# A change to a kernel

A Trainium2 kernel in Tile. Each change is traced through the code before it is run; then its result is given, and at the end why.

## The inputs

From the reference program:

~~~python
D_MODEL = 2048
BATCH = 1
SEQ = 256
DEPTH = 1
DEC_BATCH = 8
DEC_SEQ = 4
PAST_LEN = 2048
PAGE_SIZE = 128
N_META = 16
MIX_WIDTH = D_MODEL
RWKV_WIDTH = MIX_WIDTH // 2
RWKV_HEAD = 64
RWKV_HEADS = RWKV_WIDTH // RWKV_HEAD
DECAY_LORA = 64
AAA_LORA = 64
GATE_LORA = 160
RWKV_COLS = 3 * RWKV_WIDTH + DECAY_LORA + AAA_LORA + GATE_LORA
RET_WIDTH = MIX_WIDTH - RWKV_WIDTH
RET_HEADS = 4
RET_HEAD = RET_WIDTH // RET_HEADS
RET_COLS = 4 * RET_WIDTH
IN_COLS = RWKV_COLS + RET_COLS
RET_CHUNK = 128
D_FF = -(-8 * D_MODEL // (3 * 256)) * 256
RMS_EPS = 1e-6
RWKV_GN_EPS = 64e-5
RET_GN_EPS = 1e-6
ROPE_BASE = 10000.0
kernel_name = 'hybrid_rwkv7_retention_decode_step'
F32 = jnp.float32
_drawn_inputs = setup_inputs
def setup_inputs(seed: int = 0) -> dict:
    key = jax.random.key(seed)
    ks = jax.random.split(key, 32)
    n = lambda i, shape: jax.random.normal(ks[i], shape, F32)
    L = DEPTH
    return {
        'x_prompt': n(0, (BATCH, SEQ, D_MODEL)),
        'x_sample': n(1, (DEC_BATCH, DEC_SEQ, D_MODEL)),
        'state_shift': n(2, (L, DEC_BATCH, RWKV_COLS)),
        'state_rwkv': n(3, (L, DEC_BATCH, RWKV_HEADS, RWKV_HEAD, RWKV_HEAD)),
        'state_ret': 0.5 * n(4, (L, DEC_BATCH, RET_HEADS, RET_HEAD, RET_HEAD)),
        'meta_tokens': n(5, (N_META, D_MODEL)),
        'norm_mix': 1.0 + 0.05 * n(6, (L, D_MODEL)),
        'w_in': n(7, (L, D_MODEL, IN_COLS)) * D_MODEL ** -0.5,
        'rwkv_mu': jax.random.uniform(ks[8], (L, RWKV_COLS), F32),
        'rwkv_w0': jax.random.uniform(ks[9], (L, RWKV_WIDTH), F32, -6.0, -1.0),
        'rwkv_w2': n(10, (L, DECAY_LORA, RWKV_WIDTH)) * 0.1 * DECAY_LORA ** -0.5,
        'rwkv_a0': 0.1 * n(11, (L, RWKV_WIDTH)),
        'rwkv_a2': n(12, (L, AAA_LORA, RWKV_WIDTH)) * 0.5 * AAA_LORA ** -0.5,
        'rwkv_g2': n(13, (L, GATE_LORA, RWKV_WIDTH)) * GATE_LORA ** -0.5,
        'rwkv_kk': 0.85 + 0.05 * n(14, (L, RWKV_WIDTH)),
        'rwkv_ka': 1.0 + 0.05 * n(15, (L, RWKV_WIDTH)),
        'rwkv_rk': 0.1 * n(16, (L, RWKV_HEADS, RWKV_HEAD)),
        'rwkv_ln_w': 1.0 + 0.05 * n(17, (L, RWKV_WIDTH)),
        'rwkv_ln_b': 0.02 * n(18, (L, RWKV_WIDTH)),
        'w_out': n(19, (L, MIX_WIDTH, D_MODEL)) * 0.5 * MIX_WIDTH ** -0.5,
        'norm_ffn': 1.0 + 0.05 * n(20, (L, D_MODEL)),
        'w_gate': n(21, (L, D_MODEL, D_FF)) * D_MODEL ** -0.5,
        'w_up': n(22, (L, D_MODEL, D_FF)) * D_MODEL ** -0.5,
        'w_down': n(23, (L, D_FF, D_MODEL)) * D_FF ** -0.5,
        'norm_final': 1.0 + 0.05 * n(24, (D_MODEL,)),
    }
def setup_inputs(seed=0):
    import zlib
    import numpy as np
    out = dict(_drawn_inputs(seed))
    spreads = {}
    factors = {'rwkv_w2': 8.0, 'rwkv_ln_w': 5.871, 'rwkv_ln_b': 8.0}
    for name, (base, spread) in spreads.items():
        noise = np.random.default_rng([zlib.crc32(name.encode()), seed]).standard_normal(out[name].shape)
        drawn = base * np.exp(spread * noise) if base else spread * noise
        out[name] = __import__('jax').numpy.asarray(drawn.astype(out[name].dtype))
    for name, factor in factors.items():
        out[name] = (out[name] * factor).astype(out[name].dtype)
    return out
~~~

## The kernel

This version passes the check below. Parts that the changes do not touch are left out, as marked.

~~~python
import math
import numpy as np
import concourse.bass as bass
import concourse.tile as tile
from concourse import mybir
F32 = mybir.dt.float32
F32R = mybir.dt.float32r
I32 = mybir.dt.int32
AF = mybir.ActivationFunctionType
ALU = mybir.AluOpType
AX = mybir.AxisListType
P = 128
D = 2048
KT = D // P
SEQ = 256
META = 16
NB = 8
NS = 4
T = META + SEQ + NB * NS
TO = SEQ + NB * NS
NP = META + SEQ
TP = NP + NB * (NS + 1)
RW = 1024
RCOLS = 3 * RW + 64 + 64 + 160
NPAIR = 8
RH = 4
RD = 256
# ... lines 28 to 31 left out
RMS_EPS = 1e-6
GN_EPS = 64e-5
EXPH = math.exp(-0.5)
UB = [0, 16, 80, 144, 208]
NU = 5
ACC = 2
# ... lines 38 to 41 left out
WCOLS = 1024
# ... lines 43 to 67 left out
ROOM = 33000
def zcols():
    lora = 3 * RW
# ... lines 71 to 85 left out
def sequence():
    seq = [("in", i) for i in range(3)]
    for what in ORDER.split():
        h = int(what[1])
        at, n = {"p": (3 + 3 * h, 3), "r": (27 + 6 * h, 6), "g": (51 + 2 * h, 2)}[what[0]]
# ... lines 91 to 108 left out
def constants():
# ... lines 110 to 139 left out
    tt = np.arange(32) % 4
# ... lines 141 to 163 left out
    gam4 = [float(np.exp(f(lg[h] * f(4.0)))) for h in range(RH)]
    return c, rm, cs, gam4
def pack(x_prompt, x_sample, state_shift, state_rwkv, state_ret, meta_tokens, norm_mix, w_in,
# ... lines 167 to 177 left out
    pick = {"in": lambda i: w[:, tiles[i]], "out": lambda half, m: wo[half * RW:(half + 1) * RW, cols(m)],
# ... lines 179 to 182 left out
    big = np.zeros((P, -(-total // WCOLS) * WCOLS), np.float32)
    at = 0
    mats = {}
    for key, k in steps():
# ... lines 187 to 220 left out
    c, rm, cs, _ = constants()
    out["cst"], out["rmask"], out["cs"] = c, rm, ca(cs)
    return out
OUTS = {"y": (P, KT, TO), "sh": (P, 27, 9), "rwp": (NPAIR, P, 64), "rws": (NPAIR, P, NB, 64),
# ... lines 225 to 248 left out
class Timed:
    def __init__(self, plan, eng, name):
        self._plan, self._eng, self._name = plan, eng, name
    def __getattr__(self, what):
        f = getattr(self._eng, what)
        def call(*a, **k):
            self._plan.book(self._name, what, a, k)
# ... lines 256 to 347 stand in the diff
    def note(self, ap, size, count):
        self.index[ap.name] = len(self.spans)
        self.spans.append([size, count, count])
    def use(self, x, count):
        i = self.index.get(getattr(x, "name", None))
        if i is not None:
            self.spans[i][2] = count
    def place(self, limit):
        for slack in (40, 20, 10, 5, 0):
            best = None
            for key in (lambda n, a, b: (-n, a), lambda n, a, b: (-n * (b - a), a), lambda n, a, b: (a - b, -n),
                        lambda n, a, b: (a, -n), lambda n, a, b: (-n // 256, a - b)):
                size, places = self.pack(key, slack)
                if best is None or size < best[0]:
                    best = size, places
            if best[0] <= limit:
                break
        self.size, self.places = best
        assert self.size <= limit, self.size
    def pack(self, key, slack):
        done, places = [], [0] * len(self.spans)
        for i in sorted(range(len(self.spans)), key=lambda i: key(*self.spans[i])):
# ... lines 370 to 372 left out
            at = 0
            for o, n, c, d in sorted(x for x in done if x[2] <= b and a <= x[3]):
                if o - at >= size:
                    break
                at = max(at, o + n)
            places[i] = at
            done.append((at, size, a, b))
        return max(o + n for o, n, _, _ in done), places
    def take(self, size):
        i = self.taken
        assert self.spans[i][0] == size
        self.taken += 1
        return self.places[i]
class Job:
    def __init__(self, key, xs, post, cols=(0, T), need=None, ready=None, prep=None):
# ... lines 388 to 394 stand in the diff
        self.cp = pool("const", 1)
        self.wp = pool("weights", 1)
# ... lines 397 to 422 stand in the diff
            self.rooms[dt].note(ap, size, self.plan.count)
            return ap
        o = self.rooms[dt].take(size)
        flat = self.arena[dt][:shape[0], o:o + size]
        if len(shape) > 2:
            names = "abcde"[:len(shape) - 1]
            flat = flat.rearrange(f"p ({' '.join(names)}) -> p {' '.join(names)}", **dict(zip(names, shape[1:])))
        return flat
# ... lines 431 to 435 left out
    def cv(self, name, w, p0=0, p1=P):
        return self.cst[p0:p1, CV[name]:CV[name] + w]
    def load(self, part=1):
        n = WCOLS // part
        i, o = divmod(self.loaded, WCOLS)
        if o == 0:
# ... lines 442 to 458 stand in the diff
        accs = {}
        for key, k in steps():
            j = jobs[key]
            K, m = extent(key)
            n = j.cols[1] - j.cols[0]
            if k == 0:
                while self.live == ACC or j.need is not None and not j.need():
# ... lines 466 to 469 left out
                if at:
                    accs[key] = self.t([P, 512], "acc", pool=self.ap_)
                    self.live += 1
                else:
                    accs[key] = self.first = self.ps()
            acc = accs[key]
            o = at % 512
            if o == 0:
                starting = self.converted < KT
                self.convert(k + 1)
# ... lines 480 to 487 stand in the diff
            self.pe.matmul(acc[:m, :n], hi[:, o:o + m], xl, start=False, stop=False)
            self.pe.matmul(acc[:m, :n], lo[:, o:o + m], xh, start=False, stop=k == K - 1)
            at += m
            if k == K - 1:
                del accs[key]
                self.plan.add(self.evacuate(j, acc), 0, self.plan.clock["PE"] + 250)
            yield True
    def evacuate(self, j, acc):
        if j.ready is not None and j.ready not in self.done:
            n = j.cols[1] - j.cols[0]
            m = extent(j.key)[1]
            raw = self.t([P, n], "raw")
# ... lines 500 to 540 left out
    def start(self):
        I = self.I
# ... lines 543 to 559 left out
        for _ in range(WARM):
# ... lines 561 to 570 left out
    def constants(self):
        I, xr = self.I, self.xr
# ... lines 573 to 576 left out
        self.cst = self.t([P, NCV], "cst", pool=self.cp)
# ... lines 578 to 595 left out
        self.half = self.t([P, 4, 8], "half", pool=self.cp)
# ... lines 597 to 603 left out
    def mixed(self, acc, i, tag, mu, m=P, c0=0):
# ... lines 605 to 626 left out
    def lora_post(self, i):
        act, dve = self.act, self.dve
        def post(acc):
# ... lines 630 to 660 left out
            self.done.add(("lora", i))
        return post
    def lora_weights(self, p, half, z):
# ... lines 664 to 669 stand in the diff
        act.copy(hi, lw)
        yield
        dve.tensor_sub(lo, lw, hi)
        yield
        if half:
            act.copy(hi[64:96, 1, :], lo[64:96, 1, :].bitcast(F32))
        z["lora", half] = hi, lo
    def pair_jobs(self, p):
        z = {}
        def post(name, i):
            def f(acc):
                if name == "k":
                    self.plan.add(self.lora_weights(p, 0, z), 0)
                z[name] = yield from self.mixed(acc, i, "z" + name, ("mu" + name, p), c0=META - 2 if name == "r" else 0)
                if name == "v":
                    self.plan.add(self.pair(p, z), 1 + p)
            return f
        need = lambda: p < AHEAD or ("go", p - AHEAD) in self.done
        return [self.z_job(3 + 3 * p + j, post(n, 3 + 3 * p + j), need if j == 0 else None,
                           c0=META - 2 if n == "r" else 0) for j, n in enumerate("krv")]
    def pair(self, p, z):
        cst, act, dve, pe, pool = self.cv, self.act, self.dve, self.pe, self.pool
# ... lines 692 to 712 stand in the diff
        rkb = self.t([P, P], "rkb")
        dve.tensor_scalar(rkb, blk, self.pv("rk", p), None, op0=ALU.mult)
        yield
        lw = self.t([P, TP], "lw")
        act.activation(lw, pw[:, :TP], AF.Tanh, bias=self.half[:, 0, p:p + 1], scale=0.5)
        ta = self.t([P, TP], "ta")
        act.activation(ta, pa[:, :TP], AF.Tanh, bias=self.half[:, 1, p:p + 1], scale=0.5)
# ... lines 720 to 725 left out
        act.activation(kf, ta, AF.Identity, bias=self.half[:, 3, p:p + 1], scale=self.half[:, 2, p:p + 1])
# ... lines 727 to 732 left out
        ee = self.t([P, TP], "ee")
# ... lines 734 to 736 left out
        act.activation(ee, c, AF.Exp, scale=-1.0)
        dve.tensor_scalar(ta, ta, -0.5, -0.5, op0=ALU.mult, op1=ALU.add)
        yield
        act.activation(dp, dp, AF.Exp)
        rs = yield from self.rsqrt(pn[:, :TP], 1.0, 0.0, floor=1e-24)
        dve.tensor_mul(kk, kk, rs)
        ra = self.t([P, 2, TP], "ra")
        bk = self.t([P, 2, TP], "bk")
        dve.tensor_mul(bk[:, 1, :], kf, ee)
        dve.tensor_mul(ra[:, 1, META:], r[:, META:], dd[:, META:])
# ... lines 747 to 785 stand in the diff
        mar = cst("mar", 2 * P)
        for g in (1, 2), (3, 4), (0,):
            pt = self.ps()
            n = 2 if g[0] else 1
            for j, u in enumerate(g):
                pe.matmul(pt[:, j * 2 * P:(j * 2 + n) * P], bku[:, u],
                          arp[:, u, :n].rearrange("p q h c -> p (q h c)"), start=True, stop=True)
            yield
            m = len(g)
            dve.tensor_mul(sc[:, g[0]:g[-1] + 1, :n].rearrange("p u q h c -> p u (q h c)"),
                           pt[:, :m * n * P].rearrange("p (u c) -> p u c", u=m),
                           mar[:, None, :n * P].to_broadcast([P, m, n * P]))
        yield
        lo, hi = HALF
        for i, h in enumerate(HALF):
            act.copy(mt[h], sc[lo, :, 0, i, :])
# ... lines 802 to 809 stand in the diff
            pool.memset(sv[h, 0, i, :], 0.0)
        yield
        o = self.t([P, TO], "o")
        self.done.add(("mid", p))
# ... lines 814 to 821 stand in the diff
        rkc = self.t([P, TO], "rkc")
        self.dve.tensor_mul(rkc[:, :SEQ], r[:, META:NP], kf[:, META:NP])
        self.dve.tensor_mul(four(rkc[:, SEQ:]), smp(r), smp(kf))
        yield
        pq = self.ps()
        self.pe.matmul(pq[:, :TO], rkb, rkc, start=True, stop=True)
        yield
        bon = self.t([P, TO], "bon")
# ... lines 830 to 836 stand in the diff
        for g in (0, 1), (2, 3, 4):
            pt = self.ps()
            for j, u in enumerate(g):
                pe.transpose(pt[:, j * P:(j + 1) * P], bku[:, u], ident)
            yield
            act.copy(bkt[:, g[0]:g[-1] + 1].rearrange("p u h c -> p u (h c)"),
                     pt[:, :len(g) * P].rearrange("p (u c) -> p u c", c=P))
        pt = self.ps()
        for j, vu in enumerate((v0.rearrange("p q c -> p (q c)"), v[:, UB[1]:UB[3]], v[:, UB[3]:NP])):
            pe.transpose(pt[:, j * P:(j + 1) * P], vu, ident)
        yield
        pt = pt[:, :3 * P].rearrange("p (u h c) -> p u h c", h=2, c=64)
        for h, n, u0 in (hi, 0, 0), (lo, 1, 1):
# ... lines 850 to 856 stand in the diff
        dve.tensor_mul(rb.rearrange("p u q c -> p u (q c)"), mt, cst("m16", 64)[:, None, :].to_broadcast([P, NU, 64]))
        x = self.t([P, NU, 16], "xe")
        pool.tensor_copy(x, cst("i16", 16)[:, None, :].to_broadcast([P, NU, 16]))
        yield
        rr = self.t([P, NU, 16], "rr")
        dve.tensor_reduce(rr, rb.rearrange("p u q c -> p u c q"), axis=AX.X, op=ALU.add)
# ... lines 863 to 886 stand in the diff
                       cst("h16", 32).rearrange("p (q c) -> p q c", c=16)[:, None, :, :].to_broadcast([P, NU, 2, 16]))
        tt = self.t([P, NU + 1, 64], "tt")
        pool.memset(tt[:, NU], 0.0)
        dve.tensor_mul(tt[:, :NU].rearrange("p u (q c) -> p u q c", c=16), x[:, :, None, :].to_broadcast([P, NU, 4, 16]),
                       m16[:, None, :, :].to_broadcast([P, NU, 4, 16]))
        yield
        xt = self.t([P, NU, 32], "xt")
# ... lines 894 to 905 left out
        for li in range(2):
# ... lines 907 to 914 left out
            for u in range(n):
                pe.matmul(pt[:, u * 64:(u + 1) * 64], flat(yy, u), tt[:, 1 + u], start=True, stop=True)
            yield
            dve.tensor_add(tt[:, 1:NU], tt[:, 1:NU], pt[:, :n * 64].rearrange("p (u c) -> p u c", c=64))
            if li == 0:
                xc = self.t([P, n, 32], "xc")
                dve.tensor_add(xc, tt[:, 1:NU, :32], tt[:, 1:NU, 32:])
                xt = self.t([P, n, 32], "xt")
                dve.transpose(xt.rearrange("p u c -> p (u c)"), xc.rearrange("p u c -> p (u c)"))
# ... lines 924 to 930 stand in the diff
        pool.memset(rh, 0.0)
        both = lambda a: a.rearrange("p (h c) -> p h c", h=2)
        for u in range(NU):
            pt = self.ps()
            pe.matmul(pt[:, :P], sc[:, u, 0].rearrange("p h c -> p (h c)"), flat(sv, u), start=True, stop=True)
            sd = self.t([P, 64], "sd")
# ... lines 937 to 953 stand in the diff
            yield
            for hi, h in enumerate(HALF):
                nxt = st[h] if u == NU - 1 else sv[h, u + 1, hi, :]
                new = pt[h, hi * 64:hi * 64 + 64]
                if u:
                    dve.scalar_tensor_tensor(nxt, new, dl[h, u:u + 1], sd[h], op0=ALU.mult, op1=ALU.add)
                else:
# ... lines 961 to 968 stand in the diff
            pe.matmul(out, flat(sv, u), arp[:, u, 1].rearrange("p h c -> p (h c)"), start=True, stop=False)
            pe.matmul(out, flat(sav, u), sc[:, u, 1].rearrange("p h c -> p (h c)"), start=False, stop=True)
        yield
        for hi, h in enumerate(HALF):
# ... lines 973 to 979 stand in the diff
        for j in range(NB // 2):
            pe.matmul(pt[:, j * 40:(j + 1) * 40], two(s0, 2 * j),
                      axd[:, 2 * j:2 * j + 2].rearrange("p b h c -> p (b h c)"), start=True, stop=True)
        yield
        pb = pt[:, :160].rearrange("p (j b h c) -> p j b h c", b=2, h=2, c=10)
        for hi, h in enumerate(HALF):
            for b in range(2):
                act.copy(xs[h, b::2], pb[HALF[b], :, b, hi, :])
        later = lambda a, s: a[:, :, 1:9].rearrange("p b (k i) -> p b k i", i=4)[:, :, :, s:]
        cf = self.t([P, 320], "cf")
        off, parts = 0, {}
# ... lines 991 to 995 left out
        def part(a, q, s):
# ... lines 997 to 1005 left out
        pe.matmul(pt[:, :320], cst("blk", P), cf, start=True, stop=True)
# ... lines 1007 to 1010 left out
        for q, w in ((1, smp(v)), (0, xs)):
            for s in range(4):
                tv = self.t([P, NB, 2, 4 - s], "tv")
                dve.tensor_mul(tv, part(pc, q, s), each(w, s))
# ... lines 1015 to 1021 stand in the diff
        for q in range(2):
            dve.tensor_mul(four(sb[:, 1, q, :]), bs[:, q], d4.to_broadcast([P, NB, 4]))
        bt = self.t([P, P], "bt")
# ... lines 1025 to 1027 left out
        pe.transpose(pt[:, :P], sb.rearrange("p i q c -> p (i q c)"), cst("id", P))
        dve.tensor_mul(s0, s0, d4.to_broadcast([P, NB, 64]))
        yield
        sx = self.t([P, 64], "sx")
        for hi, h in enumerate(HALF):
# ... lines 1033 to 1044 left out
    def pair_out(self, p, o, bon, z):
        cst, act, dve, pe = self.cv, self.act, self.dve, self.pe
# ... lines 1047 to 1057 left out
        rs = yield from self.rsqrt(pn[:, :TO], 1.0 / 64, GN_EPS)
# ... lines 1059 to 1062 left out
        wh, wl = z["lora", 1]
# ... lines 1064 to 1075 left out
        self.os[p] = of
# ... lines 1077 to 1083 left out
            def f(acc):
                n = T - c0
                cos, sin = self.csr[:, 0, c0:], self.csr[:, 1, c0:]
                if e == 0:
                    rot = r[g] = self.t([P, 2, T], f"rot{g}")
                    dve.tensor_mul(rot[:, 0, c0:], acc[:, :n], cos)
                    dve.tensor_mul(rot[:, 1, c0:], acc[:, :n], sin)
                    return
                rot = r[g]
                tmp = self.t([P, 2, T], "rtmp")
                dve.tensor_mul(tmp[:, 0, c0:], acc[:, :n], sin)
                dve.tensor_mul(tmp[:, 1, c0:], acc[:, :n], cos)
                yield
                dve.tensor_sub(rot[:, 0, c0:], rot[:, 0, c0:], tmp[:, 0, c0:])
                dve.tensor_add(rot[:, 1, c0:], rot[:, 1, c0:], tmp[:, 1, c0:])
                yield
            return f
        def v_post(e):
            def f(acc):
                if e == 0:
                    r[2] = self.t([P, 2, T], "rv")
                dve.tensor_mul(r[2][:, e, :], acc[:, :T], self.rstd1)
                yield
                if e:
                    self.plan.add(self.ret(h, r[0], r[1], r[2]), 20 + h)
# ... lines 1109 to 1116 left out
    def ret(self, h, q, k, v):
        cst, act, dve, pe = self.cv, self.act, self.dve, self.pe
# ... lines 1119 to 1121 left out
        gam4 = self.gam4[h]
# ... lines 1123 to 1126 left out
        def states():
            for _ in range(2):
                s0 = self.t([P, 2, 2, RD], "s0r")
# ... lines 1130 to 1207 left out
        for b2 in range(NB // 2):
            s0 = s0s[b2]
# ... lines 1210 to 1232 left out
        rs = yield from self.rsqrt(pt[:, :TO], 4.0 / RD, 4 * RMS_EPS)
        dve.tensor_mul(ot, ot, rs[:, None, :].to_broadcast([P, 2, TO]))
        yield
        self.on[h] = ot
# ... lines 1237 to 1240 left out
            def f(acc):
                g = self.t([P, TO], "gate")
                self.dve.tensor_mul(g, acc[:, :TO], self.rstd1[:, META:T])
                yield
                t = self.t([P, TO], "gtan")
                self.act.activation(t, g, AF.Tanh, scale=0.5)
                yield
                self.dve.scalar_tensor_tensor(t, t, 1.0, g, op0=ALU.add, op1=ALU.mult)
                self.gates[h, e] = t
                yield
                if e:
                    yield from self.ret_out(h)
            return f
        return [Job(("in", 51 + 2 * h + e), self.xs, post(e), cols=(META, T)) for e in range(2)]
    def ret_out(self, h):
        if h not in self.on or (h, 1) not in self.gates:
            return
        on = self.on.pop(h)
# ... lines 1259 to 1272 left out
    def rstd_from(self, ssq, more=None):
# ... lines 1274 to 1282 left out
        rs = yield from self.rsqrt(ps[:n, :3], 1.0 / D, RMS_EPS)
        ps = self.ps()
        for c in range(3):
            self.pe.matmul(ps[:, c * n:(c + 1) * n], rs[:, c:c + 1].to_broadcast([n, P]), self.cv("id", n, 0, n),
# ... lines 1287 to 1289 left out
    def bridge(self):
        pt = self.ps()
        for _ in range(BRIDGE):
            self.pe.matmul(pt[:, :P], self.ones, self.ones, start=True, stop=True)
    def out_jobs(self, half):
# ... lines 1295 to 1304 stand in the diff
                dve.tensor_add(hm, hm, acc[:, :TO])
                if not half:
                    return
                yield
                if m < 8:
                    self.hn(m)
                if m == KT - 1:
                    for i in range(8, KT):
                        self.hn(i)
                    self.done.add("hs")
                yield from self.sumsq(self.ssq2, hm, m == 0)
                if m == KT - 1:
                    yield
                    rstd = yield from self.rstd_from(self.ssq2)
                    self.rstd2 = self.t([P, TO], "rstd")
                    act.copy(self.rstd2, rstd)
# ... lines 1321 to 1327 stand in the diff
        need = lambda: all(("o", k) in self.done for k in ks)
        return [Job(("out", half, m), self.xs[8 * half:], post(m), cols=(0, TO),
                    need=None if m else need, prep=None if m else prep) for m in range(KT)]
    def ffn_jobs(self):
        dve, act = self.dve, self.act
        hold = {}
        def gu_post(f, f0, up, acts, last):
            def g(acc):
# ... lines 1336 to 1375 left out
        for f0 in range(0, FT, FSTEP):
# ... lines 1377 to 1382 left out
            for m in range(KT):
                jobs.append(Job(("down", f0, m), acts, down_post(m, f1 == FT), cols=(0, TO),
                                need=lambda f=f1 - 1: ("act", f) in self.done))
        return jobs
    def final(self, sq):
        rstd = yield from self.rstd_from(self.ssq3, sq)
        for m in range(0, KT, 2):
            h = self.ht[m // 4][:, m % 4:m % 4 + 2, :]
            self.dve.tensor_mul(h, h, rstd[:, None, :].to_broadcast([P, 2, TO]))
# ... lines 1392 to 1398 stand in the diff
        jobs = [self.z_job(i, self.lora_post(i), c0=META - 2 if i else 0) for i in range(3)]
        for h in range(NPAIR):
            jobs += self.pair_jobs(h)
        for h in range(RH):
# ... lines 1403 to 1409 stand in the diff
        self.flush(all=True)
HALF = (slice(0, 64), slice(64, P))
def smp(a):
    return a[:, NP:TP].rearrange("p (b c) -> p b c", c=5)[:, :, 1:]
# ... lines 1414 to 1417 left out
def four(a):
    return a.rearrange("p (b c) -> p b c", c=4)
def body(tc, I, O):
    from contextlib import ExitStack
# ... lines 1422 to 1432 stand in the diff
    new = lambda d, kind: {k: nc.dram_tensor(k + "_draft", v.shape, F32, kind=kind).ap() for k, v in d.items()}
    return nc, new(I, "ExternalInput"), new(O, "ExternalOutput")
def kernel(**inputs):
    import concourse.bacc as _bacc
    from concourse.bass_utils import run_bass_kernel_spmd as _run
    arrays = pack(**inputs)
    nc = _bacc.Bacc("TRN2", target_bir_lowering=False, num_devices=1)
    I = {k: nc.dram_tensor(k, v.shape, mybir.dt.from_np(v.dtype), kind="ExternalInput").ap() for k, v in arrays.items()}
    O = {k: nc.dram_tensor("out_" + k, s, F32, kind="ExternalOutput").ap() for k, s in OUTS.items()}
# ... lines 1442 to 1445 left out
~~~

## The check

Each version is built for the chip and then run in the instruction-level simulator with its race detector on. The run must end, and the outputs must be finite and agree with the reference within bounds. A version can fail by a data race, a semaphore race, a deadlock, NaN or inf, wrong values, a read of memory that it has not written, or a refusal by the build. The simulator fills memory that was never written with NaN and refuses most reads of bytes that still belong to an earlier tile. Tile gives a tile its slot at its first write; tiles of one tag take their slots in the order in which the code first writes them, while other ready work may be reordered; a deadlock over slots is found when the kernel is built.

## Change 1, to the kernel above

~~~diff
--- before.py
+++ after.py
@@ -256,92 +256,129 @@
             return f(*a, **k)
         return call
 class Plan:
-    def __init__(self, nc, rooms, draft):
-        self.rooms, self.draft, self.count = rooms, draft, 0
-        self.clock = dict(PE=0.0, DVE=0.0, ACT=0.0, POOL=0.0)
-        self.ready = self.end = 0.0
-        self.mode, self.parts, self.empty, self.begun = None, {}, 0.0, 0.0
+    def __init__(self, nc, rooms, draft, log):
+        self.rooms, self.draft, self.log, self.count = rooms, draft, log, 0
+        self.clock = dict(PE=0.0, DVE=0.0, ACT=0.0, POOL=0.0, SP=0.0)
+        self.end = self.dma = 0.0
+        self.uses, self.outside = {}, ()
+        self.mode, self.parts, self.empty, self.begun, self.idle = None, {}, 0.0, 0.0, 0.0
         self.streams, self.made = [], 0
         self.pe = Timed(self, nc.tensor, "PE")
         self.dve = Timed(self, nc.vector, "DVE")
         self.act = Timed(self, nc.scalar, "ACT")
         self.pool = Timed(self, nc.gpsimd, "POOL")
         self.sp = Timed(self, nc.sync, "SP")
+    def decide(self, f):
+        if not self.draft:
+            return self.log.pop(0)
+        self.log.append(f())
+        return self.log[-1]
+    def follows(self, name, old):
+        uses = self.uses.get(old, [])
+        if uses:
+            _, done, by, _ = max(uses, key=lambda u: u[1])
+            self.uses[name] = [((0, P, 0, 1 << 30), done, by, True)]
+    @staticmethod
+    def box(x):
+        (pitch, rows), *free = x.ap
+        p, f = divmod(x.offset, pitch)
+        return p, p + rows, f, f + 1 + sum((n - 1) * abs(s) for s, n in free)
     def book(self, eng, what, a, k):
         self.count += 1
-        if self.draft:
-            for x in (*a, *k.values()):
-                for room in self.rooms.values():
-                    room.use(x, self.count)
-        if eng == "SP":
+        if not self.draft:
             return
-        free = lambda ap: math.prod(ap.shape[1:])
+        aps = [x for x in (*a, *k.values()) if hasattr(x, "shape")]
+        for x in aps:
+            for room in self.rooms.values():
+                room.use(x, self.count)
+        out, ins = aps[0], aps[1:]
+        at = 0.0
+        boxes = [(x.name, self.box(x), x is out) for x in aps if x.name not in self.outside]
+        meet = lambda a, b: a[0] < b[1] and b[0] < a[1] and a[2] < b[3] and b[2] < a[3]
+        for name, box, writes in boxes:
+            for other, done, by, written in self.uses.get(name, ()):
+                if (written or writes) and done + 100 > at and not (by == eng == "PE") and meet(box, other):
+                    at = max(at, done + (30 if by == eng else 100 if eng == "PE" else 60))
+        n = math.prod(out.shape[1:])
         if eng == "PE":
-            self.array(what, *a[:3])
-            return
+            done = self.array(what, *a[:3], at) + 170
+        elif eng == "SP":
+            self.clock[eng] = at = max(self.clock[eng] + 400, at)
+            self.dma = max(self.dma, at + 1400) + 4 * out.shape[0] * n / 320
+            done = self.dma + 600
         else:
-            n = free(a[0])
-            fixed, per, lat = {"DVE": (60, 1.05, 100), "ACT": (190, 0.84, 150), "POOL": (100, 2.2, 100)}[eng]
-            dur = fixed + per * n
-        at = max(self.clock[eng], self.ready) + dur
-        self.clock[eng] = at
-        self.end = max(self.end, at + lat)
-    def array(self, what, out, w, x):
+            part = out.shape[0] < P
+            if eng == "DVE":
+                big = max(math.prod(x.shape[1:]) for x in aps)
+                dur, tail = {"stream_shuffle": (148, 90), "transpose": (95 + 1.02 * n, 80), "tensor_reduce": (40 + 1.8 * big, 85),
+                             "tensor_tensor_scan": (65 + 2.1 * n, 85)}.get(what, (62 + 1.05 * n, 83))
+            elif eng == "ACT":
+                dur, tail = 108 + 0.83 * n, 94
+            else:
+                dur, tail = (60 + 0.85 * n, 60) if what == "memset" else (260 + 2.4 * n, 60)
+            if part and eng != "POOL":
+                dur += 110
+            self.started = max(self.clock[eng], at)
+            self.clock[eng] = at = self.started + dur
+            done = at + tail
+        for name, box, writes in boxes:
+            uses = self.uses.setdefault(name, [])
+            if writes:
+                uses[:] = [u for u in uses if not (box[0] <= u[0][0] and u[0][1] <= box[1] and box[2] <= u[0][2]
+                                                   and u[0][3] <= box[3])]
+            uses.append((box, done, eng, writes))
+        self.end = max(self.end, done + 100)
+    def array(self, what, out, w, x, ready):
         n, m, k = math.prod(x.shape[1:]), math.prod(w.shape[1:]), w.shape[0]
         up = lambda v: 32 if v <= 32 else 64 if v <= 64 else 128
         mode, part = (up(k), up(m)), (w.start_partition(), out.start_partition())
+        least = 110 if m > 64 else 58
         if w.dtype == F32R:
             mode = up(k), 128
-            dur = max(0.417 * n + 12, 107)
+            dur = max(0.417 * n + 13, 107)
         elif what == "transpose":
-            dur = max(0.83 * n + 4, 60)
+            dur = max(0.833 * n + 3, least)
         else:
-            dur = 2 * max(0.833 * n + 3, 58 if m <= 64 else 110)
+            dur = 2 * max(0.833 * n + 3, least)
         if mode != self.mode:
             self.mode, self.parts, self.empty = mode, {}, self.clock["PE"] + 90
-        at = max(self.parts.get(part, self.empty), self.ready, self.begun + 5)
+        at = max(self.parts.get(part, self.empty), self.begun + 5)
+        self.idle += max(0.0, ready - at)
+        at = max(at, ready)
         self.begun = at
         self.parts[part] = at + dur
         self.clock["PE"] = max(self.parts.values())
-        self.end = max(self.end, self.clock["PE"] + 250)
+        return at + dur
     def add(self, gen, rank, ready=None):
         self.made += 1
         self.streams.append([rank, self.made, self.clock["PE"] if ready is None else ready, gen])
         self.streams.sort(key=lambda s: s[:2])
-    def pick(self, now):
-        return next((s for s in self.streams if s[2] <= now), None)
+    def pick(self, over):
+        now = self.clock["PE"]
+        s = next((s for s in self.streams if s[2] <= now), None)
+        if s is None and over:
+            assert self.streams, "nothing left to wait for"
+            s = min(self.streams, key=lambda s: s[2])
+        return s[1] if s else 0
     def step(self, s):
-        self.ready, self.end = s[2], s[2]
+        self.end = s[2]
         try:
             next(s[3])
             s[2] = self.end if self.end > s[2] else max(s[2], self.clock["PE"]) + 300
         except StopIteration:
             self.streams.remove(s)
     def run(self, main):
-        over = False
+        over = blocked = False
         while self.streams or not over:
-            now = self.clock["PE"]
-            s = self.pick(now)
-            if s is None and not over:
-                self.ready = self.end = 0.0
-                try:
-                    if next(main):
-                        continue
-                except StopIteration:
-                    over = True
-                    continue
-            if s is None:
-                assert self.streams, "nothing left to wait for"
-                s = min(self.streams, key=lambda s: s[2])
-            self.step(s)
-    def finish(self, gen):
-        self.ready = self.end = 0.0
-        while True:
+            number = self.decide(lambda: self.pick(over or blocked))
+            blocked = False
+            if number:
+                self.step(next(s for s in self.streams if s[1] == number))
+                continue
             try:
-                next(gen)
-                self.ready = self.end
-            except StopIteration as e:
-                return e.value
+                blocked = not next(main)
+            except StopIteration:
+                over = True
 class Room:
     def __init__(self):
         self.spans, self.index, self.places, self.size, self.taken = [], {}, None, 0, 0
@@ -388,7 +425,7 @@
         self.key, self.xs, self.post, self.cols = key, xs, post, cols
         self.need, self.ready, self.prep = need, ready, prep
 class Step:
-    def __init__(self, tc, I, O, ctx, rooms, draft):
+    def __init__(self, tc, I, O, ctx, rooms, draft, log):
         self.tc, self.nc, self.I, self.O = tc, tc.nc, I, O
         self.rooms, self.draft = rooms, draft
         pool = lambda n, b, **k: ctx.enter_context(tc.tile_pool(name=n, bufs=b, **k))
@@ -397,26 +434,34 @@
         self.mp = pool("scratch", 1)
         self.ap_ = pool("acc", ACC, space=bass.MemoryType.PSUM)
         self.pp = pool("psum", 8 - ACC, space=bass.MemoryType.PSUM)
-        self.n = 0
-        self.plan = pl = Plan(self.nc, rooms, draft)
+        self.n, self.tags = 0, {}
+        self.plan = pl = Plan(self.nc, rooms, draft, log)
         self.sp = pl.sp
         if not draft:
             self.arena = {dt: self.mp.tile([P, r.size], dt, tag=f"arena_{dt}", name=f"arena_{dt}")
                           for dt, r in rooms.items()}
         self.pe, self.dve, self.act, self.pool = pl.pe, pl.dve, pl.act, pl.pool
+        pl.outside = {v.name for v in (*I.values(), *O.values())}
         self.outs = []
         self.live = 0
         self.done = set()
     def put(self, dst, src):
         self.outs.append((self.plan.clock["PE"] + LATE, dst, src))
     def flush(self, all=False):
-        while self.outs and (all or self.outs[0][0] <= self.plan.clock["PE"]):
+        due = lambda: sum(all or at <= self.plan.clock["PE"] for at, _, _ in self.outs)
+        for _ in range(self.plan.decide(due)):
             _, dst, src = self.outs.pop(0)
             self.sp.dma_start(dst, src)
     def t(self, shape, tag, dt=F32, bufs=None, pool=None):
         self.n += 1
         if pool is not None:
-            return pool.tile(shape, dt, tag=tag, name=f"{tag}_{self.n}", **({} if bufs is None else {"bufs": bufs}))
+            name = f"{tag}_{self.n}"
+            old = self.tags.setdefault(tag, [])
+            old.append(name)
+            n = {"mm": 8 - ACC, "acc": ACC}.get(tag, bufs)
+            if n and len(old) > n:
+                self.plan.follows(name, old[-1 - n])
+            return pool.tile(shape, dt, tag=tag, name=name, **({} if bufs is None else {"bufs": bufs}))
         size = math.prod(shape[1:])
         if self.draft:
             ap = self.mp.tile(shape, dt, tag=f"t{self.n}", name=f"{tag}_{self.n}")
@@ -442,17 +487,20 @@
             self.raws.append(self.t([P, WCOLS], "wr", pool=self.wp, bufs=WR))
         self.sp.dma_start(self.raws[-1][:, o:o + n], self.I["big"][i, :, o:o + n])
         self.loaded += n
-    def halve(self):
+    def cast(self):
         hi = self.t([P, 512], "wh", F32R, pool=self.wp, bufs=WS)
         lo = self.t([P, 512], "wl", F32R, pool=self.wp, bufs=WS)
         o = self.halved % WCOLS
         raw = self.raws[0][:, o:o + 512]
         self.act.copy(hi, raw)
-        self.dve.tensor_sub(lo, raw, hi)
         self.halves.append((hi, lo))
+        self.rests.append((lo, raw, hi))
         self.halved += 512
         if o + 512 == WCOLS:
             self.raws.pop(0)
+    def rest(self):
+        while self.rests:
+            self.dve.tensor_sub(*self.rests.pop(0))
     def main(self, jobs):
         total = self.I["big"].shape[0] * WCOLS
         at = 0
@@ -480,8 +528,12 @@
                 while self.loaded < min(total, at + WR * WCOLS):
                     self.load()
                 while self.halved < min(total, at + (1 if starting else WS - 1) * 512):
-                    self.halve()
+                    self.cast()
+                if starting:
+                    self.rest()
                 hi, lo = self.halves.pop(0)
+            if o == 256:
+                self.rest()
             self.convert(k + 3)
             xh, xl = (v[:, j.cols[0]:j.cols[1]] for v in j.xs[k])
             self.pe.matmul(acc[:m, :n], hi[:, o:o + m], xh, start=k == 0, stop=False)
@@ -664,6 +716,9 @@
         act, dve = self.act, self.dve
         lw = self.t([P, 2, P], "lw")
         self.sp.dma_start(lw, self.I["lora"][p, :, 2 * half:2 * half + 2])
+        if not half:
+            z["s0"] = self.t([P, NB, 64], "s0")
+            self.sp.dma_start(z["s0"], self.I["s0w"][p])
         yield
         hi = self.t([P, 2, P], "lwh", F32R)
         lo = self.t([P, 2, P], "lwl", F32R)
@@ -692,21 +747,19 @@
         blk = cst("blk", P)
         while p >= PAIRS and ("mid", p - PAIRS) not in self.done:
             yield
-        while not all(("lora", i) in self.done for i in range(3)) or len(z) < 4:
+        while not all(("lora", i) in self.done for i in range(3)) or len(z) < 5:
             yield
         while p >= PMAX and ("pair", p - PMAX) not in self.done:
             yield
         self.done.add(("go", p))
         pw = self.ps()
-        k, r, v, (wh, wl) = z["k"], z["r"], z["v"], z["lora", 0]
+        k, r, v, s0, (wh, wl) = z["k"], z["r"], z["v"], z["s0"], z["lora", 0]
         xw, xa = self.xw
         pa = self.ps()
         pe.matmul(pw[:, :TP], wh[:, 0, :], xw, start=True, stop=False)
         pe.matmul(pa[:, :TP], wh[:, 1, :], xa, start=True, stop=False)
         pe.matmul(pw[:, :TP], wl[:, 0, :], xw, start=False, stop=True)
         pe.matmul(pa[:, :TP], wl[:, 1, :], xa, start=False, stop=True)
-        s0 = self.t([P, NB, 64], "s0")
-        self.sp.dma_start(s0, self.I["s0w"][p])
         kk = self.t([P, TP], "kk")
         sq = self.t([P, TP], "sqk")
         act.activation(kk, k, AF.Copy, scale=self.pv("kk", p))
@@ -747,39 +800,40 @@
         yield
         dve.tensor_mul(ta, ta, kk)
         dve.tensor_mul(ra[:, 0, :], kk, dp)
-        yield
-        dve.tensor_mul(bk[:, 0, :], ta, ee)
+        arp = self.t([P, NU, 2, 2, 64], "arp")
+        bku = self.t([P, NU, P], "bku")
+        v0 = self.t([P, 2, 64], "v0")
         ax = self.t([P, NB, 10], "ax")
         axd = self.t([P, NB, 2, 10], "axd")
         bs = self.t([P, 2, NB, 4], "bs")
         d4 = self.t([P, NB, 1], "d4")
+        pool.memset(arp[:, 0], 0.0)
+        for hi, h in enumerate(HALF):
+            pool.memset(arp[h, 1:, :, 1 - hi], 0.0)
+        pool.memset(bku[:, 0], 0.0)
+        pool.memset(v0, 0.0)
+        yield
+        dve.tensor_mul(bk[:, 0, :], ta, ee)
         pool.memset(ax, 0.0)
         pool.memset(axd, 0.0)
+        yield
+        units = lambda a: a[..., META:NP].rearrange("p q (u c) -> p u q c", c=64)
+        act.copy(bku[:, 0].rearrange("p (q c) -> p q c", q=2)[:, :, :META], bk[:, :, :META])
+        act.copy(bku[:, 1:].rearrange("p u (q c) -> p u q c", q=2), units(bk))
+        act.copy(v0[:, 1, :META], v[:, :META])
+        for hi, h in enumerate(HALF):
+            act.copy(arp[h, 0, 0, hi, :META], ra[h, 0, :META])
+            act.copy(arp[h, 1:, :, hi], units(ra[h]))
         pool.tensor_copy(ax[:, :, 0:4], smp(ra[:, 0, :]))
         pool.tensor_copy(ax[:, :, 5:9], smp(ra[:, 1, :]))
-        for hi, h in enumerate(HALF):
-            pool.tensor_copy(axd[h, :, hi, :], ax[h])
         pool.tensor_copy(bs[:, 0], smp(bk[:, 0, :]))
         pool.tensor_copy(bs[:, 1], smp(bk[:, 1, :]))
         dl = self.t([P, NU], "dl")
         pool.tensor_copy(dl[:, 0:1], dd[:, META - 1:META])
         pool.tensor_copy(dl[:, 1:], dd[:, UB[1] + 63:NP:64])
         pool.tensor_copy(d4, smp(dd)[:, :, 3:4])
-        arp = self.t([P, NU, 2, 2, 64], "arp")
-        bku = self.t([P, NU, P], "bku")
-        v0 = self.t([P, 2, 64], "v0")
-        pool.memset(arp[:, 0], 0.0)
         for hi, h in enumerate(HALF):
-            pool.memset(arp[h, 1:, :, 1 - hi], 0.0)
-        pool.memset(bku[:, 0], 0.0)
-        pool.memset(v0, 0.0)
-        act.copy(bku[:, 0].rearrange("p (q c) -> p q c", q=2)[:, :, :META], bk[:, :, :META])
-        act.copy(v0[:, 1, :META], v[:, :META])
-        units = lambda a: a[..., META:NP].rearrange("p q (u c) -> p u q c", c=64)
-        for hi, h in enumerate(HALF):
-            act.copy(arp[h, 0, 0, hi, :META], ra[h, 0, :META])
-            act.copy(arp[h, 1:, :, hi], units(ra[h]))
-        act.copy(bku[:, 1:].rearrange("p u (q c) -> p u q c", q=2), units(bk))
+            pool.tensor_copy(axd[h, :, hi, :], ax[h])
         yield
         sc = self.t([P, NU, 2, 2, 64], "sc")
         mt = self.t([P, NU, 64], "mt")
@@ -802,8 +856,11 @@
         bkt = self.t([P, NU, 2, 64], "bkt")
         sv = self.t([P, NU, 2, 64], "sv")
         sav = self.t([P, NU, 2, 64], "sav")
-        tok = self.by_token(v, v0, bku, bkt, sv, sav)
-        tt = yield from self.inverse(mt, tok)
+        self.plan.add(self.by_token(p, v, v0, bku, bkt, sv, sav), 1 + p)
+        self.plan.add(self.sample(p, v, ax, axd, bs, d4, s0), 1 + p)
+        tt = yield from self.inverse(mt)
+        while ("tok", p) not in self.done:
+            yield
         act.copy(sc[lo, :, 0, 1, :], sc[hi, :, 0, 1, :])
         for i, h in enumerate(HALF):
             act.copy(sc[h, :, 0, i, :], arp[h, :, 0, i, :])
@@ -814,8 +871,11 @@
         self.plan.add(self.lora_weights(p, 1, z), 0)
         bon = yield from self.bonus(r, kf, v, rkb)
         yield
-        sample = self.sample(p, v, ax, axd, bs, d4, o, s0)
-        yield from self.units(p, sc, bkt, sv, sav, tt, arp, dl, o, sample)
+        yield from self.units(p, sc, bkt, sv, sav, tt, arp, dl, o)
+        while ("xs", p) not in self.done:
+            yield
+        pool.tensor_copy(four(o[:, SEQ:]), self.xs_of.pop(p)[:, :, 5:9])
+        yield
         yield from self.pair_out(p, o, bon, z)
         self.done.add(("pair", p))
     def bonus(self, r, kf, v, rkb):
@@ -830,7 +890,7 @@
         self.dve.tensor_mul(bon[:, :SEQ], pq[:, :SEQ], v[:, META:NP])
         self.dve.tensor_mul(four(bon[:, SEQ:]), four(pq[:, SEQ:TO]), smp(v))
         return bon
-    def by_token(self, v, v0, bku, bkt, sv, sav):
+    def by_token(self, p, v, v0, bku, bkt, sv, sav):
         act, pe = self.act, self.pe
         ident = self.cv("id", P)
         lo, hi = HALF
@@ -850,7 +910,9 @@
             act.copy(sav[hi, u0::2], pt[h, n:])
             act.copy(sv[hi, u0::2, 0], pt[h, n:, 0])
             act.copy(sv[lo, u0::2, 1], pt[h, n:, 1])
-    def inverse(self, mt, other):
+        yield
+        self.done.add(("tok", p))
+    def inverse(self, mt):
         cst, act, dve, pe, pool = self.cv, self.act, self.dve, self.pe, self.pool
         m16 = cst("m16", 64).rearrange("p (q c) -> p q c", c=16)
         rb = self.t([P, NU, 4, 16], "rb")
@@ -863,24 +925,21 @@
         yield
         tm = self.t([P, NU, 16], "tm")
         ems = []
-        for s in range(15):
-            rs = self.t([P, NU, 16], "rs")
-            dve.stream_shuffle(rs, rr, [16 * (i // 16) + s for i in range(32)])
-            if s % 4 == 3:
-                next(other, None)
-            yield
-            pool.tensor_mul(tm[:, :, s + 1:], rs[:, :, s + 1:], x[:, :, s:s + 1].to_broadcast([P, NU, 15 - s]))
-            if s == 8 or s == 12:
-                li = len(ems)
-                em = self.t([P, NU, 64], "em")
-                pool.memset(em[:, NU - 1], 0.0)
-                dve.tensor_mul(em[:, :NU - 1], mt[:, 1:],
-                               cst("lvl", 128)[:, li * 64:(li + 1) * 64][:, None, :].to_broadcast([P, NU - 1, 64]))
-                ems.append(em)
-            yield
-            pool.tensor_add(x[:, :, s + 1:], x[:, :, s + 1:], tm[:, :, s + 1:])
-        for _ in other:
-            yield
+        for c in (0, 5), (5, 10), (10, 15):
+            rs = self.t([P, 5, NU, 16], "rs")
+            for s in range(*c):
+                dve.stream_shuffle(rs[:, s - c[0]], rr, [16 * (i // 16) + s for i in range(32)])
+            yield
+            for s in range(*c):
+                pool.tensor_mul(tm[:, :, s + 1:], rs[:, s - c[0], :, s + 1:],
+                                x[:, :, s:s + 1].to_broadcast([P, NU, 15 - s]))
+                pool.tensor_add(x[:, :, s + 1:], x[:, :, s + 1:], tm[:, :, s + 1:])
+        for li in range(2):
+            em = self.t([P, NU, 64], "em")
+            pool.memset(em[:, NU - 1], 0.0)
+            dve.tensor_mul(em[:, :NU - 1], mt[:, 1:],
+                           cst("lvl", 128)[:, li * 64:(li + 1) * 64][:, None, :].to_broadcast([P, NU - 1, 64]))
+            ems.append(em)
         yield
         xm = self.t([P, NU, 32], "xm")
         dve.tensor_mul(xm.rearrange("p u (q c) -> p u q c", c=16), x[:, :, None, :].to_broadcast([P, NU, 2, 16]),
@@ -924,7 +983,7 @@
                 spread(xt)
             yield
         return tt
-    def units(self, p, sc, bkt, sv, sav, tt, arp, dl, o, other):
+    def units(self, p, sc, bkt, sv, sav, tt, arp, dl, o):
         act, dve, pe, pool = self.act, self.dve, self.pe, self.pool
         st = self.t([P, 64], "st")
         rh = self.t([P, 2, 64], "rh")
@@ -937,17 +996,14 @@
             if u:
                 for hi, h in enumerate(HALF):
                     act.activation(sd[h], sv[h, u, hi, :], AF.Copy, scale=dl[h, u:u + 1])
-            next(other, None)
             yield
             for hi, h in enumerate(HALF):
                 act.copy(rh[h, hi], pt[h, hi * 64:hi * 64 + 64])
-            next(other, None)
             yield
             pt = self.ps()
             pe.matmul(pt[:, :P], two(tt, u), rh.rearrange("p h c -> p (h c)"), start=True, stop=True)
             yield
             act.copy(sav[HALF[0], u], both(pt[HALF[0], :P]))
-            next(other, None)
             yield
             pt = self.ps()
             pe.matmul(pt[:, :P], flat(bkt, u), flat(sav, u), start=True, stop=True)
@@ -961,8 +1017,6 @@
                     act.activation(nxt, new, AF.Copy, scale=dl[h, u:u + 1])
             yield
         self.put(self.O["rwp"][p], st)
-        for _ in other:
-            yield
         pt = self.ps()
         for u in range(1, NU):
             out = pt[:, (u - 1) * P:u * P]
@@ -973,7 +1027,7 @@
             act.copy(o[h, :SEQ].rearrange("p (u c) -> p u c", c=64),
                      pt[h].rearrange("p (u h c) -> p u h c", h=2, c=64)[:, :, hi])
         yield
-    def sample(self, p, v, ax, axd, bs, d4, o, s0):
+    def sample(self, p, v, ax, axd, bs, d4, s0):
         cst, act, dve, pe, pool = self.cv, self.act, self.dve, self.pe, self.pool
         xs = self.t([P, NB, 10], "xs")
         pt = self.ps()
@@ -1015,7 +1069,8 @@
                 yield
                 dve.tensor_add(later(xs, s), later(xs, s), tv)
                 yield
-        pool.tensor_copy(four(o[:, SEQ:]), xs[:, :, 5:9])
+        self.xs_of[p] = xs
+        self.done.add(("xs", p))
         sb = self.t([P, 2, 2, 32], "sb")
         pool.tensor_copy(four(sb[:, 0, 0, :]), xs[:, :, 0:4])
         pool.tensor_copy(four(sb[:, 0, 1, :]), smp(v))
@@ -1295,10 +1350,8 @@
         dve, act = self.dve, self.act
         def post(m):
             def f(acc):
-                if half == 0 and m % 4 == 0:
-                    ht = self.t([P, 4, TO], "ht")
-                    self.sp.dma_start(ht, self.I["xT"][:, m:m + 4, META:])
-                    self.ht.append(ht)
+                if half == 0 and m % 4 == 0 and m < 12:
+                    residual(m + 4)
                 if half and m == 0:
                     self.ssq2 = self.t([P, TO], "ssq2")
                 hm = self.ht[m // 4][:, m % 4, :]
@@ -1321,7 +1374,13 @@
                     self.done.add("rstd2")
             return f
         ks = range(8 * half, 8 * half + 8)
+        def residual(m):
+            ht = self.t([P, 4, TO], "ht")
+            self.sp.dma_start(ht, self.I["xT"][:, m:m + 4, META:])
+            self.ht.append(ht)
         def prep():
+            if half == 0:
+                residual(0)
             for k in ks:
                 act.copy(self.xh[:, k, :TO], self.os[k])
                 dve.tensor_sub(self.xl[:, k, :TO], self.os[k], self.xh[:, k, :TO])
@@ -1392,7 +1451,7 @@
             self.sp.dma_start(self.O["y"][:, m:m + 2, :], h)
     def build(self, gam4):
         self.gam4 = gam4
-        self.os, self.on, self.gates, self.ht = [None] * KT, {}, {}, []
+        self.os, self.on, self.gates, self.ht, self.xs_of = [None] * KT, {}, {}, [], {}
         self.xh = self.t([P, KT, T], "xh", F32R, pool=self.cp)
         self.xl = self.t([P, KT, T], "xl", F32R, pool=self.cp)
         self.xs = [(self.xh[:, k, :], self.xl[:, k, :]) for k in range(KT)]
@@ -1403,7 +1462,7 @@
             jobs += self.ret_jobs(h) + self.gate_jobs(h)
         jobs += self.out_jobs(0) + self.out_jobs(1) + self.ffn_jobs()
         jobs = {j.key: j for j in jobs}
-        self.raws, self.halves, self.loaded, self.halved = [], [], 0, 0
+        self.raws, self.halves, self.rests, self.loaded, self.halved = [], [], [], 0, 0
         self.start()
         self.plan.run(self.main(jobs))
         self.sp.dma_start(self.O["sh"], self.shout)
@@ -1422,11 +1481,12 @@
     gam4 = constants()[3]
     rooms = {F32: Room(), F32R: Room()}
     nc = draft(I, O)
-    Step(tile.TileContext(nc[0]).__enter__(), nc[1], nc[2], ExitStack(), rooms, True).build(gam4)
-    rooms[F32R].place(ROOM)
+    log = []
+    Step(tile.TileContext(nc[0]).__enter__(), nc[1], nc[2], ExitStack(), rooms, True, log).build(gam4)
+    rooms[F32R].place(4200)
     rooms[F32].place(ROOM - rooms[F32R].size)
     with ExitStack() as ctx:
-        Step(tc, I, O, ctx, rooms, False).build(gam4)
+        Step(tc, I, O, ctx, rooms, False, log).build(gam4)
 def draft(I, O):
     import concourse.bacc as _bacc
     nc = _bacc.Bacc("TRN2", target_bir_lowering=False, num_devices=1)
~~~

### Trace

1. Inventory, in diff order.
- `Plan`: a cost model with per-name `uses`, a `decide` log replayed by the second build, `pick` returning a stream number. `finish` is removed.
- `Step.__init__`, `flush`, `t`: take the log, record outside names, track pool tags.
- `halve` becomes `cast` (allocates `wh` and `wl`, writes `hi`, queues `(lo, raw, hi)`) and `rest` (writes `lo`).
- `main`: `rest` runs under `if starting:` and at `o == 256`.
- `lora_weights`: `s0` loads there when `half` is 0. `pair` waits for `len(z) < 5`.
- `pair`: memsets and copies for `arp`, `bku`, `v0`, `axd` are reordered. `by_token` and `sample` become streams with the flags `("tok", p)` and `("xs", p)`.
- `inverse`: `rs` becomes `[P, 5, NU, 16]`, in three chunks.
- `units`, `sample`: `other` is gone; `xs` is passed through `xs_of`.
- `out_jobs`: `residual`, loaded one group ahead.
- `build`, `body`: new lists, F32R place limit 4200, shared log.

2. Plan and log. Can the replay diverge? The draft appends one value per `decide` call, and the real build pops one per call. Between decisions control flow depends on `done`, `live`, `need` and lists, which both builds update alike. Clock-dependent choices printed here are `pick` and the `due` count in `flush`, and both pass through `decide`. In `run`, number 0 advances main, and numbers start at 1 because `made` is raised before use. That closes for the printed lines.

3. `cast` and `rest`: who writes `lo`, and when? Formerly `self.act.copy(hi, raw)` and `self.dve.tensor_sub(lo, raw, hi)` were adjacent, so every pair in `halves` was complete. Now `self.halves.append((hi, lo))` publishes a pair whose `lo` is only in `rests`. Its sole writer is `self.dve.tensor_sub(*self.rests.pop(0))`, reached from the two calls in `main`.

4. Startup by hand. The first key is `("in", 0)`, K = 16. With m = 128 a 512-column block holds four steps, so `o` is 0, 128, 256, 384.
- at = 0, k = 0: `starting = self.converted < KT` is true. The bound is `at + 512`; one cast makes `halved` 512. `if starting: self.rest()` writes this `lo`. It is popped and read after its write. At `o == 256` the queue is empty.
- at = 512 (k = 2, as the first two keys alternate) and at = 1024 (k = 4): the same, `halved` 1024, then 1536, as long as `starting` holds.
- at = 1536, k = 6: the preceding step called `self.convert(k + 3)` with 8. If fewer than 16 are converted, `starting` is still true, one cast gives 2048, and `rest` runs.

5. The transition. Steps k = 13 to 15 call `convert` with 16, 17 and 18, and the step k = 15 reads `j.xs[15]`, so all 16 input pieces have to be converted by then. At at = 3584, k = 14, is the block prepared? `halved` is exactly 3584, since each starting block cast only itself. `starting` is false there. The loop runs to `at + (WS - 1) * 512` and casts block 3584 first, then those ahead. Each `lo` goes into `rests`. `if starting:` is not taken there. `hi, lo = self.halves.pop(0)` takes block 3584. Then `if o == 256:` is tested with `o` = 0 and is not taken.

6. The next instructions are `pe.matmul(... hi[:, o:o + m], xh ...)` and `self.pe.matmul(acc[:m, :n], lo[:, o:o + m], xh, start=False, ...)` with `o` = 0. Has `lo` a writer yet? Its `tensor_sub` is traced only when `o` reaches 256. If this key has m = 128, that is two steps later; if m = 32, eight steps later. Either way at least two matmuls read the low half first. A dependency tracker that follows code order sees a read with no earlier write, so it cannot order the later subtraction in front of it.

7. Could a hidden line save it? `convert` is left out, so the exact step where `converted` reaches KT is unseen. If it were reached before k = 12, the transition would fall on at = 3072, where `halved` is also exactly 3072; the fault only moves. `rest` is a new name and every new call stands in the diff. An earlier `cast` from `start` would likewise be a changed line. WS is unseen; with WS at least 2 the loop casts this block, and with WS = 1 the pop would find an empty list. The suspicion stands.

8. Steady state after that. At `o == 256` of block 3584 all queued low halves are written, including those ahead. At at = 4096 the popped pair was rested, and the new cast is rested at 256, before its own turn, if WS - 1 is at least 2. Raw tiles: `self.raws.pop(0)` can precede the subtraction, but in this steady state `main` calls `load` at `o == 0`, after the `rest` at 256, so the slot's next write follows the last read. Only the transition block fails.

9. Pair streams. `z` holds `s0`, `("lora", 0)`, k, r, v: five entries before `("lora", 1)`, which is added after `mid`. `v0`'s memset precedes `act.copy(v0[:, 1, :META], ...)`. `axd` copies follow both `ax` copies in code. `sav`, `sv`, `bkt` are read in `units` after `("tok", p)`. `xs_of[p]` is set before `("xs", p)`. These close.

10. `inverse`. Chunk (0, 5) writes `rs[:, 0..4]`; chunk (10, 15) uses `s - 10` from 0 to 4; each index read was written. For s = 14 the width is 1. `em` is made from `mt` before the products that need it.

11. `out_jobs`. `prep` loads group 0 and posts at m = 0, 4, 8 load groups 4, 8, 12, so `self.ht[m // 4]` exists at each use. `residual` is defined before any call. The limit 4200 for F32R room cannot be summed from the printed spans.

12. Weighing: the finding of steps 5 and 6 is certain on every schedule, and early. The space assertions are only unknown. The forecast is a read of a `wl` tile before anything has written it. Tile gives a slot only at the first write, so this may surface as an error during the build or in the simulator, but its nature is a read of unwritten memory.

Verdict before the run: it reads memory that it has not written, or goes out of bounds (chance of passing: 5 in 100).

### Result

The version read memory that it had not written, or went out of bounds.

~~~text
RuntimeError: Attempt to read data for sbuf tensor wl_36_271 (id: 36) accessed memory that's potentially conflicting with
  - wl_23_182 (line 464, 
~~~

## Trying a fix

Steps 5 and 6 of the trace found this: `wl_36` is a low half read before its deferred subtraction, so its bytes still belong to the earlier `wl_23`. The message is cut after "line 464". The popped pair must be completed before its first matmul, whichever phase queued it.

~~~diff
--- before.py
+++ after.py
@@ -530,7 +530,7 @@
                 while self.halved < min(total, at + (1 if starting else WS - 1) * 512):
                     self.cast()
-                if starting:
+                hi, lo = self.halves.pop(0)
+                if self.rests and self.rests[0][0] is lo:
                     self.rest()
-                hi, lo = self.halves.pop(0)
             if o == 256:
                 self.rest()
~~~

`halves` and `rests` grow in the same order, so an unwritten popped `lo` is the head of `rests`. It is now written before the matmuls, both at startup and at the transition, while later blocks keep the deferral to `o == 256`. No tile or decision is added and no `wl` slot order changes. The main risk is a second fault in the reordered pair streams, which the early stop would have hidden. Chance of passing: 80 in 100.

The patched version passed the check.

The run confirms that completing the popped pair's `lo` before its matmuls clears the reported read, and that no second fault follows under this check; the patched version was not run on a chip. The patch cures the fault. It gives up a little of the deferral: at the transition `rest` also writes the low halves queued ahead. The forecast's "later blocks keep the deferral" rests on the left-out WS being at least 3.

## Why change 1 failed

The deciding rule, from the code and the checker's stated behaviour, is that a tile must be written, in code order, before it is read. Before the change `halve` traced `self.dve.tensor_sub(lo, raw, hi)` ahead of `self.halves.append((hi, lo))`, so no pair in the queue lacked its low half.

A chip would be harmed too: the code gives the matmul no earlier write to wait for, so it would use whatever the slot held. How large the error would be was not measured.

The trace in hindsight. The forecast before the run was right, and steps 5 and 6 decided it. Recounted, 512, 1024, 1536, 2048 and 3584 hold, as do two steps for m = 128 and eight for m = 32. Step 8's "Only the transition block fails" rests on its own condition about WS, whose value is left out; with WS = 2 later blocks would fail as well. The exact transition in step 5 rests on the left-out `convert`. The failing run settles step 7's doubt that a hidden line might write `lo`, and step 12's whether a space assertion would stop the build first. The patched version passed, so the lines that steps 9 to 11 closed showed no second fault under the check.

To carry over. When a change splits the making of a queued pair of tiles and defers one half, check for each item consumed, in every mode of the loop, that its deferred write is issued before its first read. The first item after the start-up mode ends is the one to follow by hand first.
